# A change to a kernel

A Trainium2 kernel in raw Bass. Each change is traced through the code before it is run; then its result is given, and at the end why.

## The inputs

From the reference program:

~~~python
D_MODEL = 1024
BATCH = 1
SEQ = 1024
DEPTH = 2
CHUNK = 64
HEAD_DIM = 64
N_MIXERS = 2
SWA_Q_HEADS = 16
SWA_KV_HEADS = 4
SWA_WINDOW = 128
SWA_WIN_CHUNKS = SWA_WINDOW // CHUNK
FOX_HEADS = 16
FOX_QBLOCK = 128
D_FF = -(-8 * D_MODEL // (3 * 256)) * 256
ROPE_THETA = 10000.0
RMS_EPS = 1e-6
NEG_INF = -1e30
N_A_LAYERS = (DEPTH + 1) // 2
N_B_LAYERS = DEPTH // 2
kernel_name = "hybrid_swa_sink_fox_trunk"
_drawn_inputs = setup_inputs
def setup_inputs(seed: int = 0) -> dict:
    key = jax.random.key(seed)
    ks = jax.random.split(key, 16)
    f32 = jnp.float32
    D = D_MODEL
    swa_in_w = (SWA_Q_HEADS + 2 * SWA_KV_HEADS) * HEAD_DIM
    fox_in_w = 3 * FOX_HEADS * HEAD_DIM + FOX_HEADS
    x = jax.random.normal(ks[0], (BATCH, SEQ, D), f32)
    norm_mix = 1.0 + 0.05 * jax.random.normal(ks[1], (DEPTH, D), f32)
    norm_ffn = 1.0 + 0.05 * jax.random.normal(ks[2], (DEPTH, D), f32)
    swa_w_in = jax.random.normal(ks[3], (N_A_LAYERS, D, swa_in_w), f32) * D ** -0.5
    swa_sinks = jax.random.normal(ks[4], (N_A_LAYERS, SWA_Q_HEADS), f32)
    swa_w_out = jax.random.normal(ks[5], (N_A_LAYERS, SWA_Q_HEADS * HEAD_DIM, D), f32) * (SWA_Q_HEADS * HEAD_DIM) ** -0.5
    fox_w_in = jax.random.normal(ks[6], (N_B_LAYERS, D, fox_in_w), f32) * D ** -0.5
    fox_f_bias = (jnp.linspace(1.0, 6.0, FOX_HEADS, dtype=f32)[None, :]
                  + 0.1 * jax.random.normal(ks[7], (N_B_LAYERS, FOX_HEADS), f32))
    fox_w_out = jax.random.normal(ks[8], (N_B_LAYERS, FOX_HEADS * HEAD_DIM, D), f32) * (FOX_HEADS * HEAD_DIM) ** -0.5
    ffn_w_gate_up = jax.random.normal(ks[9], (DEPTH, D, 2 * D_FF), f32) * D ** -0.5
    ffn_w_down = jax.random.normal(ks[10], (DEPTH, D_FF, D), f32) * D_FF ** -0.5
    norm_final = 1.0 + 0.05 * jax.random.normal(ks[11], (D,), f32)
    return {"x": x, "norm_mix": norm_mix, "norm_ffn": norm_ffn,
            "swa_w_in": swa_w_in, "swa_sinks": swa_sinks, "swa_w_out": swa_w_out,
            "fox_w_in": fox_w_in, "fox_f_bias": fox_f_bias, "fox_w_out": fox_w_out,
            "ffn_w_gate_up": ffn_w_gate_up, "ffn_w_down": ffn_w_down,
            "norm_final": norm_final}
def setup_inputs(seed=0):
    import zlib
    import numpy as np
    out = dict(_drawn_inputs(seed))
    spreads = {}
    factors = {'swa_sinks': 8.0}
    for name, (base, spread) in spreads.items():
        noise = np.random.default_rng([zlib.crc32(name.encode()), seed]).standard_normal(out[name].shape)
        drawn = base * np.exp(spread * noise) if base else spread * noise
        out[name] = __import__('jax').numpy.asarray(drawn.astype(out[name].dtype))
    for name, factor in factors.items():
        out[name] = (out[name] * factor).astype(out[name].dtype)
    return out
~~~

## The kernel

This version passes the check below. Parts that the changes do not touch are left out, as marked.

~~~python
import numpy as np
from contextlib import ExitStack
import concourse.bass as bass
from concourse import mybir
FP32 = mybir.dt.float32
F32R = mybir.dt.float32r
BF16 = mybir.dt.bfloat16
ALU = mybir.AluOpType
ACT = mybir.ActivationFunctionType
AX = mybir.AxisListType
P = 128
SEQ = 1024
D = 1024
KD = D // P
TT = SEQ // P
HALF = SEQ // 2
HD = 64
CHUNK = 64
SWA_Q, SWA_KV = 16, 4
GQ = SWA_Q // SWA_KV
FOX_H = 16
D_FF = 2816
FT = D_FF // P
FF_GROUPS = (8, 6, 8)
# ... lines 25 to 31 left out
def trunk(nc, x, norm_mix, norm_ffn, swa_w_in, swa_sinks, swa_w_out, fox_w_in, fox_f_bias, fox_w_out,
          w_gate_up, w_down, norm_final, rope, masks, out):
    ctx = ExitStack()
    with ctx:
        base = (nc.sbuf_base + 63) // 64 * 64
# ... lines 37 to 59 stand in the diff
        o_lo = [at(f"o_lo{h}", (188, 156)[h], [P, KD, HALF], F32R) for h in range(2)]
# ... lines 61 to 74 left out
        work_c = at("work_c", 180, [P, SEQ])
# ... lines 76 to 82 stand in the diff
        a_sum = [at(f"a_sum{i}", 48 + 2 * i, [P, KH, P]) for i in range(4)]
# ... lines 84 to 105 left out
        def small(name, shape, dt=FP32):
            size = int(np.prod(shape[1:])) * (2 if dt == BF16 else 4)
            t = nc.alloc_sbuf_tensor_at(name, shape, dt, offset=base + small_at[0], align_bytes=8)
            small_at[0] += (size + 7) // 8 * 8
            assert base + small_at[0] <= nc.sbuf_usable_end
            return t
# ... lines 112 to 123 left out
        psum_l = [small(f"psum_l{i}", [P, GQ]) for i in range(6)]
        sink_e = [small(f"sink_e{i}", [P, GQ]) for i in range(4)]
# ... lines 126 to 132 stand in the diff
        part_lo = [at(f"part_lo{i}", 128 + 4 * i, [P, SEQ], F32R) for i in range(2)]
        wf_raw = at("wf_raw", 184, [P, KD, FOX_H])
# ... lines 135 to 137 left out
        psum = nc.alloc_psum_tensor("psum", [P, 8 * HALF], FP32)
        bank = [psum[:, i * HALF:(i + 1) * HALF] for i in range(8)]
        x_scr = nc.dram_tensor("x_scr", [P, KD, SEQ], FP32).ap()
        fox_qk = [nc.dram_tensor(f"fox_qk_{w}", [2 * FOX_H * HD, SEQ], FP32).ap() for w in ("hi", "lo")]
        fox_v = nc.dram_tensor("fox_v", [FOX_H // 2 * P, TT, P], FP32).ap()
        hid_scr = nc.dram_tensor("hid_scr", [P, FT, SEQ], FP32).ap()
        cum_scr = nc.dram_tensor("cum_scr", [FOX_H, SEQ], FP32).ap()
        def sem(name):
            return ctx.enter_context(nc.semaphore(name))
# ... lines 147 to 153 left out
        ones_ready = sem("ones_ready")
# ... lines 155 to 210 left out
        x_stored = sem("x_stored")
# ... lines 212 to 222 left out
        def wait(eng, s, value):
            if not (isinstance(value, int) and value <= 0):
                eng.wait_ge(s, value)
# ... lines 226 to 260 left out
        def apart(eng):
            eng.nop(nofuse=True)
        block = ctx.enter_context(nc.Block())
        class Attention:
# ... lines 265 to 271 stand in the diff
                self.max_done = sem(f"{name}_max_done")
# ... lines 273 to 277 left out
                self.t_done = sem(f"{name}_t_done")
                self.p_act, self.p_dve = sem(f"{name}_p_act"), sem(f"{name}_p_dve")
                self.pv_done = sem(f"{name}_pv_done")
                self.oh_done = sem(f"{name}_oh_done")
                self.o_free = sem(f"{name}_o_free")
# ... lines 283 to 287 left out
                self.blocks = [[[(0, 0, 1), (1, 0, 2)]], [[(2, 0, 3)], [(3, 0, 4)]]] + \
                    [[[(t, 0, 4)], [(t, 4, t - 3)]] for t in range(4, TT)] if self.fox else [[0]] * TT
# ... lines 290 to 308 stand in the diff
                return self.tiles[s][-1] // 2 if self.fox else s
            def completes(self, s):
                return not self.fox or self.tiles[s][-1] % 2 == 1
        SWA_EARLY = 2
        T_BANKS = (4, 5, 7)
# ... lines 314 to 321 stand in the diff
        N_CONST = 7
# ... lines 323 to 338 stand in the diff
            return slice(e * HD, (e + 1) * HD)
        def fox_w(t):
            return (t + 1) * P
        def fox_at(t):
# ... lines 343 to 352 stand in the diff
            return bank[O_BANK][:, 0:2 * P].rearrange("p (c h q) -> p h c q", c=2, h=2)
        def swa_out(o, u, s):
            return o[s // 4][:, 2 * u:2 * u + 2, s % 4 * P:(s % 4 + 1) * P].rearrange("p h (c q) -> p h c q", c=2)
        def fox_pieces(blocks, tb, p):
            at0, found = 0, []
            for t, k, n in blocks:
                found.append((p[:, k:k + n, t % 2 * P:t % 2 * P + P],
                              tb[:, at0:at0 + n * P].rearrange("p (b q) -> p b q", q=P)))
                at0 += n * P
# ... lines 362 to 371 stand in the diff
                      "fox": fox_w_out[0].rearrange("(k p) n -> p k n", p=P)}
# ... lines 373 to 377 left out
        def _(sp):
            def load_w(c, p, src, n=KD, into=w_raw):
                wait(sp, w_split, c - 1)
                sp.dma_start(into[p][:, 0:n, :], src).then_inc(w_loaded[p], 16)
# ... lines 382 to 385 left out
            def load_out(c0, view, layer):
                sp.wait_ge(mm_done, 2 * (c0 + 1))
                load_a(layer, 0, 0)
# ... lines 389 to 405 stand in the diff
# ... lines 406 to 408 left out
            def swap_keys(i):
# ... lines 410 to 425 stand in the diff
                sp.dma_start(a_raw[q][:, 0, :, :], strip(gu_view[layer], j)).then_inc(a_loaded[q], 16)
                sp.dma_start(a_raw[q][:, 1, :, :], strip(gu_view[layer], FT + j)).then_inc(a_loaded[q], 16)
            def store_hid(layer, j, q):
                sp.wait_ge(hid_done, 2 * (FT * layer + j + 1))
                sp.dma_start(hid_scr[:, bass.ds(j, 1), :], hid_out[q][:, :].unsqueeze(1)).then_inc(hid_stored[q], 16)
            def load_ffn(layer, c0, stored_x):
# ... lines 432 to 475 left out
                for gi, cd, t0, n in d_groups(c0)[1:]:
                    for m in range(KD):
                        load_d(cd, m, t0, n)
                        if gi == 1 and m % 2:
                            if m == 1:
                                sp.wait_ge(mm_done, 2 * cd)
                            load_set(2, m // 2, t0 + n)
            def attention_loads(a):
# ... lines 484 to 499 stand in the diff
                k = 2 if a.fox else 0
# ... lines 501 to 513 stand in the diff
# ... lines 514 to 557 left out
            for p in range(2):
                sp.wait_ge(out_stored[p], 16 * TT // 2)
# ... lines 560 to 568 stand in the diff
                    for i, t in enumerate(a.tiles[s]):
                        sc = score[sl][:, fox_at(t):fox_at(t) + fox_w(t)]
                        last = nc.gpsimd.tensor_tensor(sc, sc, inv_l[sl][:, i:i + 1].to_broadcast([P, fox_w(t)]),
                                                       ALU.mult)
                    last.then_inc(a.norm_done, 1)
                else:
                    sc = swa_score[sl][:, :].rearrange("p (b w) -> p b w", b=4)
                    nc.gpsimd.tensor_tensor(sc, sc, inv_l[sl][:, :].unsqueeze(2).to_broadcast([P, 4, P]),
                                            ALU.mult).then_inc(a.norm_done, 1)
            def pair_norms(a, pi, last):
                for i in range(2 * a.steps):
# ... lines 580 to 591 stand in the diff
                a00, a01 = a_block(q, 0), a_block(q, 1)
                a10, a11 = a_raw[q][:, 1, 0:KH, :], a_block(q, 6)
                for n, (dst, in0, in1, op) in enumerate(((0, a10, a11, ALU.add), (1, a00, a10, ALU.subtract),
                                                         (2, a_sum[0][:, :, :], a00, ALU.subtract),
                                                         (3, a01, a_sum[2][:, :, :], ALU.subtract))):
                    wait(pool, a_low, NP * (r - 1) + 3 + n)
                    wait(pool, a_summed, 4 * r + n)
                    nc.gpsimd.tensor_tensor(a_sum[dst][:, :, :], in0, in1, op).then_inc(a_summed, 1)
# ... lines 600 to 659 left out
        def _(act):
# ... lines 661 to 688 left out
            def value_copy(p, n, into, before=None):
                if before is not None:
                    act.wait_ge(stored[p], before)
                for h in range(2):
                    act.wait_ge(part_t, 2 * n + h + 1)
                    nc.scalar.activation(into[p][:, half(h)], bank[4 + h], ACT.Copy).then_inc(value_high, 1)
            def store_part(p, before, dst, m):
                act.wait_ge(part_low, before + 1)
                for t, d in ((part_hi, dst[0]), (part_lo, dst[1])):
                    act.dma_start(d[bass.ds(m * P, P), :], t[p][:, :].bitcast(FP32)).then_inc(stored[p], 16)
            def store_value(p, m):
                act.wait_ge(value_high, 2 * (SWA_V + m + 1))
# ... lines 701 to 707 stand in the diff
                    for i, t in enumerate(a.tiles[s]):
                        sc = score[sl][:, fox_at(t):fox_at(t) + fox_w(t)]
                        last = nc.scalar.activation(sc, sc, ACT.Exp, bias=neg_max[sl][:, i:i + 1], scale=-1.0,
                                                    accum_out=psum_l[sl][:, i:i + 1])
                    last.then_inc(a.exp_done, 1)
                    return
                for b in range(4):
                    at0 = slice(b * P, (b + 1) * P)
                    nc.scalar.activation(swa_score[sl][:, at0], bank[s % 4][:, at0], ACT.Exp,
                                         bias=neg_max[sl][:, b:b + 1], scale=-SCALE,
                                         accum_out=psum_l[sl][:, b:b + 1] if b < 1 else None)
                nc.scalar.activation(sink_e[sl][:, :], sink_e[sl][:, :], ACT.Exp).then_inc(a.exp_done, 1)
            def probs_high(a, u, e, s):
                g = a.group(s)
                par = g % 2
                if not a.fox and s % 2:
# ... lines 724 to 774 stand in the diff
                apart(act)
# ... lines 776 to 981 left out
        def _(dve):
# ... lines 983 to 1013 left out
            def scale_half(c, h, dst, src):
                dve.wait_ge(mm_done, 2 * c + h + 1)
                V.tensor_tensor(dst[:, half(h)], src, rstd_lin[:, half(h)], ALU.mult).then_inc(evac_done, 1)
# ... lines 1017 to 1021 left out
            def value_strip(c, p, n):
                dve.wait_ge(value_high, 2 * n)
                for h in range(2):
# ... lines 1025 to 1042 stand in the diff
                    return
                V.tensor_reduce(neg_max[sl][:, :], bank[s % 4].rearrange("p (b w) -> p b w", b=4), AX.X, ALU.min)\
                    .then_inc(swa_row, 1)
                row = neg_max[sl][:, :].rearrange("p (c h) -> p c h", c=2)
                sink = sinks[:, 2 * u:2 * u + 2].unsqueeze(1).to_broadcast([P, 2, 2])
                dve.wait_ge(swa_row, 2 * n + 1)
                V.scalar_tensor_tensor(out=row, in0=row, scalar=SCALE, in1=sink, op0=ALU.mult, op1=ALU.min)\
                    .then_inc(swa_row, 1)
                dve.wait_ge(swa_row, 2 * (n + 1))
# ... lines 1052 to 1058 stand in the diff
                    m = len(a.tiles[s])
                    V.reciprocal(inv_l[sl][:, 0:m], psum_l[sl][:, 0:m]).then_inc(a.inv_done, 1)
                else:
                    V.tensor_reduce(psum_l[sl][:, 1:4], swa_score[sl][:, P:4 * P].rearrange("p (b w) -> p b w", b=3),
                                    AX.X, ALU.add).then_inc(a.rows_done, 1)
                    dve.wait_ge(a.rows_done, n + 1)
                    V.tensor_tensor(psum_l[sl][:, :], psum_l[sl][:, :], sink_e[sl][:, :], ALU.add)\
                        .then_inc(a.sum_done, 1)
                    dve.wait_ge(a.sum_done, n + 1)
                    V.reciprocal(inv_l[sl][:, :], psum_l[sl][:, :]).then_inc(a.inv_done, 1)
            def probs_copy(a, u, e, s):
# ... lines 1070 to 1100 stand in the diff
                    if not a.fox and (ahead := a_step(a, pi, i + a.ahead["inverse"], last)):
                        inverse(a, *ahead)
                    probs_copy(a, u, e, s)
                    if ahead := a_step(a, pi, i + a.ahead["scores"], last):
# ... lines 1105 to 1129 stand in the diff
                    dve.wait_ge(mm_done, 2 * c + h + 1)
                    xs = x_t[:, bass.ds(m, 1), half(h)]
                    V.tensor_tensor(xs, bank[2 * p + h].unsqueeze(1), xs, ALU.add).then_inc(evac_done, 1)
# ... lines 1133 to 1406 left out
        def _(pe):
# ... lines 1408 to 1483 left out
            def h_wait(base):
# ... lines 1485 to 1501 stand in the diff
                            ww = min(HALF, w - cc)
                            ps = psum[:, at0 + fox_at(t) + cc:at0 + fox_at(t) + cc + ww]
# ... lines 1504 to 1510 left out
                else:
                    for b in range(4):
                        c = 2 * s + b // 2
                        first = (c - 1) * CHUNK if c % 2 else c * CHUNK
# ... lines 1515 to 1521 left out
                        if c == 0:
                            last = T.matmul(bank[s % 4][:, b * P + CHUNK:(b + 1) * P], ident_bf[:, :], big_bf[:, :],
# ... lines 1524 to 1539 stand in the diff
                        sources = [b * P for b in range(4)]
                    for b, at0 in enumerate(sources):
# ... lines 1542 to 1568 stand in the diff
# ... lines 1569 to 1572 left out
                last.then_inc(a.pv_done, 1)
# ... lines 1574 to 1579 left out
            def out_early(a, i):
                if i < 2 * a.steps - 2:
# ... lines 1582 to 1620 stand in the diff
# ... lines 1621 to 1656 left out
            def ffn(layer, c0, k):
# ... lines 1658 to 1673 left out
                t0 = FT * layer
                for gi, cd, t, n in d_groups(c0):
                    def set_wait(h, i, t=t, gi=gi, n=n):
                        pe.wait_ge(set_low, t0 + t + (i + 1 if gi == 0 else n))
                    mh, ml = set_hi[gi % 2], set_lo[gi % 2]
                    chunk(cd, 0, n, mh, ml, set_wait, w=(dw_hi, dw_lo), order=None if gi else K_ORDER)
# ... lines 1680 to 1686 stand in the diff
                    pe.wait_ge(start_copy, t - 3)
                    pe.wait_ge(h_ready, t - 3)
                for k in range(KD):
                    at0 = t % 4 * D + k * P
                    last = T.transpose(psum[:, at0:at0 + P], start_x[t][:, k * P:(k + 1) * P], ident[:, :])
                last.then_inc(xin_t, 1)
            def start_wait(h, k):
                if k == 0:
                    pe.wait_ge(h_ready, TT if h else TT // 2 + 1)
# ... lines 1696 to 1756 left out
~~~

## The check

Each version is built for the chip and then run in the instruction-level simulator with its race detector on. The run must end, and the outputs must be finite and agree with the reference within bounds. A version can fail by a data race, a semaphore race, a deadlock, NaN or inf, wrong values, a read of memory that it has not written, or a refusal by the build. The simulator fills memory that was never written with NaN and refuses most reads of bytes that still belong to an earlier tile.

## Change 1, to the kernel above

~~~diff
--- before.py
+++ after.py
@@ -37,23 +37,20 @@
         def at(name, kib, shape, dt=FP32):
             return nc.alloc_sbuf_tensor_at(name, shape, dt, offset=base + int(kib * 1024))
         x_t = at("x_t", 0, [P, KD, SEQ])
-        fox_p = [at(f"fox_p{i}", 16 * i, [P, TT, 2 * P]) for i in range(2)]
+        fox_p = [[at(f"fox_p{e}{g}", (6 * e, 12 + 8 * e)[g], [P, (6, TT)[g], 2 * P]) for g in range(2)] for e in range(2)]
         swa_p = [at(f"swa_p{i}", 32 + 2 * i, [P, HALF]) for i in range(2)]
         h_hi = at("h_hi", 32, [P, KD, SEQ], F32R)
         h_lo = at("h_lo", 64, [P, KD, SEQ], F32R)
         x_fin = at("x_fin", 32, [P, KD, SEQ])
         score = [at(f"score{i}", (32, 36, 40, 44, 88, 92)[i], [P, SEQ]) for i in range(6)]
-        fox_values = [at(f"fox_values{i}", 48 + 4 * i, [P, TT, HD]) for i in range(2)]
-        v_low_part = [at(f"v_low_part{i}", 56 + i, [P, 2 * P]) for i in range(2)]
-        joint = [at(f"joint{i}", 58 + i, [P, 2 * P]) for i in range(2)]
         swa_score = [at(f"swa_score{i}", 40 + 2 * i, [P, HALF]) for i in range(4)]
         swa_own = [at(f"swa_own{i}", (136, 48)[i], [P, TT, P]) for i in range(2)]
         swa_crossed = [at(f"swa_crossed{i}", 52 + 4 * i, [P, TT, P]) for i in range(2)]
-        fox_q_hi = [at(f"fox_q_hi{i}", 64 + 12 * i, [P, SEQ], F32R) for i in range(2)]
-        fox_q_lo = [at(f"fox_q_lo{i}", 68 + 12 * i, [P, SEQ], F32R) for i in range(2)]
-        fox_k = [at(f"fox_k{i}", 72 + 12 * i, [P, SEQ], F32R) for i in range(2)]
-        fox_first = [at("fox_first_q_hi", 142, [P, SEQ], F32R), at("fox_first_q_lo", 146, [P, SEQ], F32R),
-                     at("fox_first_k", 150, [P, SEQ], F32R), at("fox_first_v", 160, [P, TT, HD])]
+        fox_loads = [[[at(f"fox_{w}{e}_{n}", k, [P, SEQ], F32R) for w, k in zip(("q_hi", "q_lo", "k"), ks)]
+                      for e, ks in enumerate(heads)] + [at(f"fox_v_{n}", kv, [P, TT, P])]
+                     for n, heads, kv in (("even", ((60, 124, 132), (120, 128, 136)), 52),
+                                          ("odd", ((64, 68, 72), (76, 80, 84)), 48),
+                                          ("first", ((142, 146, 150), (158, 162, 166)), 192))]
         swa_q = at("swa_q", 0, [P, SWA_Q // 2, SEQ])
         swa_keys = at("swa_keys", 120, [P, SWA_KV, SEQ])
         o_hi = [at(f"o_hi{h}", (172, 140)[h], [P, KD, HALF], F32R) for h in range(2)]
@@ -76,7 +73,7 @@
         diag_lin = at("diag", 172, [P, TT, P])
         sq_lin = [at(f"sq_lin{i}", 108 + 2 * i, [P, HALF]) for i in range(2)]
         sq_ffn = [at(f"sq_ffn{i}", 92 + 2 * i, [P, HALF]) for i in range(2)]
-        cum_all = [at(f"cum_all{i}", (136, 60)[i], [P, SEQ]) for i in range(2)]
+        cum_all = [at(f"cum_all{i}", (56, 28, 136)[i], [P, SEQ]) for i in range(3)]
         gate_out = [at(f"gate_out{i}", 4 * i, [P, SEQ]) for i in range(2)]
         hid_out = [at(f"hid_out{i}", 8 + 4 * i, [P, SEQ]) for i in range(2)]
         a_raw = [at(f"a_raw{i}", 32 + 8 * i, [P, 2, KD, P]) for i in range(2)]
@@ -126,7 +123,6 @@
         inv_l = [small(f"inv_l{i}", [P, GQ]) for i in range(6)]
         eps_c = small("eps_c", [P, 1])
         warm = small("warm", [P, 1])
-        no_keys = small("no_keys", [P, P])
         start_ssq = small("start_ssq", [P, TT])
         part_hi = [at(f"part_hi{i}", 120 + 4 * i, [P, SEQ], F32R) for i in range(2)]
         value_part = [at(f"value_part{i}", 120 + 4 * i, [P, SEQ]) for i in range(2)]
@@ -265,7 +261,6 @@
             def __init__(self, name):
                 self.name, self.fox = name, name == "fox"
                 self.units = FOX_H if self.fox else SWA_KV
-                self.qk_dmas, self.v_dmas = 6, 1
                 self.qk_in = [sem(f"{name}_qk_in{e}") for e in range(2)]
                 self.v_in = [sem(f"{name}_v_in{e}") for e in range(2)]
                 self.qk_done = sem(f"{name}_qk_done")
@@ -290,19 +285,21 @@
                 self.fills = [len(b) for b in self.blocks]
                 self.unit_fills = sum(self.fills)
                 self.groups = TT // 2 if self.fox else TT
+                self.total = self.groups * (self.units // 2 if self.fox else self.units)
                 n = 2 * self.unit_fills
                 self.turns = [T_BANKS[i % 3] for i in range(n)]
                 if n % 3 == 1:
                     self.turns[-1] = T_BANKS[1]
-            def count(self, u, s):
-                return self.steps * u + s
+            def count(self, u, e, s):
+                return 2 * self.steps * u + 2 * s + e if self.fox else self.steps * u + s
             def ring(self, e, s):
-                return (self.steps * e + s) % self.rings
-            def fill(self, u, s):
-                return self.unit_fills * u + sum(self.fills[:s])
-            def bank_of(self, u, e, s, j):
-                f = self.fill(u if isinstance(u, int) else e, s) + j
-                n = len(self.turns)
+                return (2 * s + e if self.fox else self.steps * e + s) % self.rings
+            def local(self, e, s):
+                return 2 * sum(self.fills[:s]) + e * self.fills[s] if self.fox else self.unit_fills * e + s
+            def fill(self, u, e, s):
+                return 2 * self.unit_fills * u + self.local(e, s) if self.fox else self.unit_fills * u + s
+            def bank_of(self, e, s, j):
+                f, n = self.local(e, s) + j, len(self.turns)
                 ago = next(d for d in range(1, n) if self.turns[(f - d) % n] == self.turns[f % n])
                 return bank[self.turns[f % n]], ago
             def group(self, s):
@@ -314,8 +311,6 @@
         O_BANK = 6
         swa, fox = Attention("swa"), Attention("fox")
         cum_in = [sem(f"fox_cum_in{e}") for e in range(2)]
-        fox_moved = sem("fox_moved")
-        fox_joined = sem("fox_joined")
         swa_row = sem("swa_row")
         keys_in = [sem(f"keys_in{i}") for i in range(2)]
         v_crossed = [sem(f"v_crossed{i}") for i in range(2)]
@@ -323,16 +318,18 @@
         NEWTON_STEPS = 6
         GATE_STEPS = 16
         def a_step(a, pi, i, last):
-            if i < 2 * a.steps:
-                return 2 * pi + i // a.steps, i // a.steps, i % a.steps
-            return None if last else (2 * pi + 2, 0, i - 2 * a.steps)
+            n = 2 * a.steps
+            if i >= n and last:
+                return None
+            ahead, i = i // n, i % n
+            if a.fox:
+                return pi + ahead, i % 2, i // 2
+            return 2 * (pi + ahead) + i // a.steps, i // a.steps, i % a.steps
         def a_done(a, pi, i, first):
-            if i < 0:
-                return None
             if i == 0:
-                return None if first else (2 * pi - 1, 1, a.steps - 1, pi - 1)
-            e, s = (i - 1) // a.steps, (i - 1) % a.steps
-            return (2 * pi + e, e, s, pi) if a.completes(s) else None
+                return None if first else (pi - 1 if a.fox else 2 * pi - 1, 1, a.steps - 1)
+            u, e, s = a_step(a, pi, i - 1, True)
+            return (u, e, s) if not a.fox or (e and a.completes(s)) else None
         def cols(t, a, n=P):
             return t[:, a:a + n]
         def rows(e):
@@ -343,10 +340,11 @@
             return {1: P, 3: HALF}.get(t, 0)
         def fox_copied(u, f):
             if f < 0:
-                u, f = u - 1, f + fox.unit_fills
-            s = next(s for s in range(fox.steps) if f < sum(fox.fills[:s + 1]))
-            j = f - sum(fox.fills[:s])
-            return (fox.p_dve, (fox.steps - 1) * u + s) if j else (fox.p_act, fox.steps * u + s + 1)
+                u, f = u - 1, f + 2 * fox.unit_fills
+            e, s = next((e, s) for s in range(fox.steps) for e in range(2) if f < fox.local(e, s) + fox.fills[s])
+            if f > fox.local(e, s):
+                return fox.p_dve, 2 * (fox.steps - 1) * u + 2 * (s - 1) + e + 1
+            return fox.p_act, 2 * fox.steps * u + 2 * s + e + 1
         def swa_copied(n):
             return (swa.p_dve, (n + 1) // 2) if n % 2 else (swa.p_act, n // 2 + 1)
         def swa_result():
@@ -362,10 +360,10 @@
             return found
         def swa_k(u, r):
             return swa_keys[rows(r), u // 2 + (0 if r == u % 2 else 2), :]
-        def fox_operands(u, e):
-            if isinstance(u, int) and u == 0:
-                return fox_first
-            return [b[e] for b in (fox_q_hi, fox_q_lo, fox_k, fox_values)]
+        def fox_operands(u, b):
+            return fox_loads[2 if isinstance(u, int) and u == 0 else b]
+        def fox_cum(u, e):
+            return cum_all[2 if isinstance(u, int) and u == 0 and e == 0 else e]
         w_in_view = {"swa": swa_w_in[0].rearrange("(k p) n -> p k n", p=P),
                      "fox": fox_w_in[0].rearrange("(k p) n -> p k n", p=P)}
         w_out_view = {"swa": swa_w_out[0].rearrange("(k p) n -> p k n", p=P),
@@ -389,17 +387,25 @@
                 load_a(layer, 1, 1)
                 for j in range(4, 2 * KD):
                     load_out_w(c0, view, j)
-            def load_qk(a, u, e):
-                hi, lo = fox_qk
-                wait(sp, a.qk_done, a.steps * (u - 1))
-                q_hi, q_lo, k = fox_operands(u, e)[:3]
-                for r in range(2):
-                    sp.dma_start(q_hi[rows(r), :].bitcast(FP32), hi[bass.ds(u * HD, HD), :]).then_inc(a.qk_in[e], 16)
-                    sp.dma_start(k[rows(r), :].bitcast(FP32), fox_qk[r][bass.ds((FOX_H + u) * HD, HD), :])\
-                        .then_inc(a.qk_in[e], 16)
-                    sp.dma_start(q_lo[rows(r), :].bitcast(FP32), lo[bass.ds(u * HD, HD), :]).then_inc(a.qk_in[e], 16)
-                wait(sp, a.max_done, a.steps * (u - 1))
-                sp.dma_start(cum_all[e][:, :], cum_scr[bass.ds(u, 1), :].to_broadcast([P, SEQ])).then_inc(cum_in[e], 16)
+            def load_heads(a, u, b):
+                wait(sp, a.max_done, 2 * a.steps * (u - 1))
+                for e in range(2):
+                    q_hi, q_lo, k = fox_operands(u, b)[e]
+                    for r in range(2):
+                        sp.dma_start(q_hi[rows(r), :].bitcast(FP32), fox_qk[0][bass.ds((2 * u + e) * HD, HD), :])\
+                            .then_inc(a.qk_in[b], 16)
+                        sp.dma_start(k[rows(r), :].bitcast(FP32), fox_qk[r][bass.ds((FOX_H + 2 * u + e) * HD, HD), :])\
+                            .then_inc(a.qk_in[b], 16)
+                        sp.dma_start(q_lo[rows(r), :].bitcast(FP32), fox_qk[1][bass.ds((2 * u + e) * HD, HD), :])\
+                            .then_inc(a.qk_in[b], 16)
+            def load_cum(a, u):
+                for e in range(2):
+                    wait(sp, a.max_done, a.count(u - 1, e, a.steps - 1) + 1)
+                    sp.dma_start(fox_cum(u, e)[:, :], cum_scr[bass.ds(2 * u + e, 1), :].to_broadcast([P, SEQ]))\
+                        .then_inc(cum_in[e], 16)
+            def load_v(a, u, b):
+                wait(sp, a.pv_done, a.groups * (u - 1))
+                sp.dma_start(fox_operands(u, b)[2][:, :, :], fox_v[bass.ds(u * P, P), :, :]).then_inc(a.v_in[b], 16)
             def swap_halves(c):
                 sp.wait_ge(evac_done, 2 * c + 2)
                 wait(sp, c_ready, c)
@@ -410,16 +416,14 @@
                 sp.wait_ge(c_ready, SWA_Q // 2 + i + 1)
                 for r in range(2):
                     sp.dma_start(swa_keys[rows(r), 2 + i, :], swa_keys[rows(1 - r), i, :]).then_inc(keys_in[i], 16)
-            def load_v(a, u, e, pi):
-                wait(sp, a.pv_done, a.groups * (u - 1))
-                sp.dma_start(fox_operands(u, e)[3][:, :, :], fox_v[bass.ds(pi * P, P), :, rows(e)]).then_inc(a.v_in[e], 16)
             def cross_values(i):
                 sp.wait_ge(value_high, 2 * (i + 1))
                 sp.dma_start(swa_crossed[i][rows(0), 1:TT, :], swa_own[i][rows(0), 1:TT, :]).then_inc(v_crossed[i], 16)
                 sp.dma_start(swa_crossed[i][rows(1), 1:TT, :], swa_own[i][rows(1), 0:TT - 1, :]).then_inc(v_crossed[i], 16)
-            def load_unit(a, u, e, pi):
-                load_qk(a, u, e)
-                load_v(a, u, e, pi)
+            def load_pair(a, u, b):
+                load_heads(a, u, b)
+                load_v(a, u, b)
+                load_cum(a, u)
             def load_a(layer, j, q):
                 r = FT * layer + j
                 wait(sp, a_low, NP * (r - 1))
@@ -484,16 +488,18 @@
                 if a.fox:
                     sp.wait_ge(gate_stored, 16)
                     sp.wait_ge(stored[0], 16 * FOX_H + 16)
-                    load_unit(a, 0, 0, 0)
+                    sp.wait_ge(x_stored, 16 * (2 * KD + 1))
+                    load_pair(a, 0, 0)
                 sp.wait_ge(mm_done, 2 * (C_O1 if a.fox else C_O0))
                 if a.fox:
-                    load_qk(a, 1, 1)
+                    load_heads(a, 1, 1)
                     for p in range(2):
                         sp.wait_ge(stored[p], 16 * FOX_H + 16 * FOX_H // 4)
-                    load_v(a, 1, 1, 0)
-                    with sp.Fori(1, a.units // 2) as pi:
-                        for e in range(2):
-                            load_unit(a, 2 * pi + e, e, pi)
+                    load_v(a, 1, 1)
+                    load_cum(a, 1)
+                    with sp.Fori(1, a.units // 4) as i:
+                        for b in range(2):
+                            load_pair(a, 2 * i + b, b)
                 else:
                     for i in range(2):
                         cross_values(i)
@@ -501,13 +507,13 @@
                 for j in range(2, 4):
                     load_out_w(C_O1 if a.fox else C_O0, w_out_view[a.name], j)
                 if a.fox:
-                    sp.wait_ge(a.pv_done, a.groups * a.units - 1)
+                    sp.wait_ge(a.pv_done, a.total - 1)
                 else:
                     sp.wait_ge(a.qk_done, a.steps * a.units)
                 sp.dma_start(x_t[:, 0:2, :], x_scr[:, 0:2, :]).then_inc(x_back[k], 16)
                 for t0, t1 in ((2, 4), (4, 6), (6, KD)):
-                    if a.fox and t0 == 4:
-                        sp.wait_ge(a.pv_done, a.groups * a.units)
+                    if a.fox and t0 == 2:
+                        sp.wait_ge(a.pv_done, a.total)
                     sp.dma_start(x_t[:, t0:t1, :], x_scr[:, t0:t1, :]).then_inc(x_back[k + 1], 16)
             sp.dma_start(ident[:, :], masks[:, 0:P]).then_inc(ident_in, 16)
             for t in range(TT):
@@ -560,9 +566,8 @@
         @block.gpsimd
         def _(pool):
             nc.gpsimd.memset(ones[:, :], 1.0).then_inc(ones_ready, 1)
-            nc.gpsimd.memset(no_keys[:, :], 0.0).then_inc(ones_ready, 1)
             def norm_probs(a, u, e, s):
-                n = a.count(u, s)
+                n = a.count(u, e, s)
                 sl = a.ring(e, s)
                 pool.wait_ge(a.inv_done, n + 1)
                 if a.fox:
@@ -580,12 +585,13 @@
                     if ahead := a_step(a, pi, i + a.ahead["norm"], last):
                         norm_probs(a, *ahead)
             def attention(a):
-                for s in range(a.ahead["norm"]):
-                    norm_probs(a, 0, 0, s)
+                for i in range(a.ahead["norm"]):
+                    norm_probs(a, *a_step(a, 0, i, False))
                 pair_norms(a, 0, False)
                 if a.fox:
-                    with pool.Fori(1, a.units // 2 - 1) as pi:
-                        pair_norms(a, pi, False)
+                    with pool.Fori(0, a.units // 4 - 1) as i:
+                        for d in (1, 2):
+                            pair_norms(a, 2 * i + d, False)
                 pair_norms(a, a.units // 2 - 1, True)
             def weight_sums(r, q):
                 pool.wait_ge(a_loaded[q], 16 * (r - q) + 32)
@@ -701,7 +707,7 @@
                 act.dma_start(fox_v[bass.ds(m * P, P), :, :].rearrange("p t d -> p (t d)"), value_part[p][:, :])\
                     .then_inc(stored[p], 16)
             def exps(a, u, e, s):
-                n = a.count(u, s)
+                n = a.count(u, e, s)
                 sl = a.ring(e, s)
                 act.wait_ge(a.max_done, n + 1)
                 if a.fox:
@@ -724,51 +730,41 @@
                     return
                 wait(act, a.pv_done, a.groups * u + g - 1)
                 blocks = a.blocks[s][0]
-                tb = a.bank_of(u, e, s, 0)[0]
-                act.wait_ge(a.t_done, a.fill(u, s) + 1)
+                tb = a.bank_of(e, s, 0)[0]
+                act.wait_ge(a.t_done, a.fill(u, e, s) + 1)
                 if a.fox:
-                    for dst, src in fox_pieces(blocks, tb, fox_p[par]):
+                    for dst, src in fox_pieces(blocks, tb, fox_p[e][par]):
                         last = nc.scalar.activation(dst, src, ACT.Copy)
                     last.then_inc(a.p_act, 1)
                 else:
                     nc.scalar.activation(swa_p[par][:, :], tb, ACT.Copy).then_inc(a.p_act, 1)
-            def result_high(a, u, e, s, pi):
-                g = a.group(s)
-                pb = bank[O_BANK]
-                if a.fox:
-                    act.wait_ge(fox_joined, a.groups * u + g + 1)
-                    apart(act)
-                    nc.scalar.activation(o_hi[g // 2][rows(e), bass.ds(pi, 1), g % 2 * 2 * P:(g % 2 + 1) * 2 * P],
-                                         joint[g % 2][rows(e), :].unsqueeze(1), ACT.Copy).then_inc(a.oh_done, 1)
-                else:
-                    act.wait_ge(a.pv_done, a.groups * u + g + 1)
-                    nc.scalar.activation(swa_out(o_hi, u, s), swa_result(), ACT.Copy).then_inc(a.oh_done, 1)
-            def move(a, u, e, s, pi):
+            def result_high(a, u, e, s):
                 g = a.group(s)
                 act.wait_ge(a.pv_done, a.groups * u + g + 1)
-                nc.scalar.activation(v_low_part[g % 2][rows(0), :], bank[O_BANK][rows(1), 0:2 * P], ACT.Copy)\
-                    .then_inc(fox_moved, 1)
+                if a.fox:
+                    apart(act)
+                    nc.scalar.activation(o_hi[g // 2][:, bass.ds(u, 1), g % 2 * 2 * P:(g % 2 + 1) * 2 * P],
+                                         bank[O_BANK][:, 0:2 * P].unsqueeze(1), ACT.Copy).then_inc(a.oh_done, 1)
+                else:
+                    nc.scalar.activation(swa_out(o_hi, u, s), swa_result(), ACT.Copy).then_inc(a.oh_done, 1)
             def pair_act(a, pi, first, last):
                 for i in range(2 * a.steps):
                     u, e, s = a_step(a, pi, i, last)
                     probs_high(a, u, e, s)
                     if ahead := a_step(a, pi, i + a.ahead["exps"], last):
                         exps(a, *ahead)
-                    if done := a_done(a, pi, i - 1 if a.fox else i, first):
+                    if done := a_done(a, pi, i, first):
                         result_high(a, *done)
-                    if a.fox and (done := a_done(a, pi, i, first)):
-                        move(a, *done)
                 if last:
-                    if a.fox:
-                        move(a, 2 * pi + 1, 1, a.steps - 1, pi)
-                    result_high(a, 2 * pi + 1, 1, a.steps - 1, pi)
+                    result_high(a, *a_step(a, pi, 2 * a.steps - 1, last))
             def attention(a):
-                for s in range(a.ahead["exps"]):
-                    exps(a, 0, 0, s)
+                for i in range(a.ahead["exps"]):
+                    exps(a, *a_step(a, 0, i, False))
                 pair_act(a, 0, True, False)
                 if a.fox:
-                    with act.Fori(1, a.units // 2 - 1) as pi:
-                        pair_act(a, pi, False, False)
+                    with act.Fori(0, a.units // 4 - 1) as i:
+                        for d in (1, 2):
+                            pair_act(a, 2 * i + d, False, False)
                 pair_act(a, a.units // 2 - 1, False, True)
             def squares(m, g, h):
                 act.wait_ge(sq_used, SQ_USED[g] + 2 * m + h - 1)
@@ -1025,18 +1021,18 @@
                     scale_half(c, h, work_c, bank[2 * p + h])
                 low(c + 2, p)
             def scores(a, u, e, s):
-                n = a.count(u, s)
+                n = a.count(u, e, s)
                 sl = a.ring(e, s)
-                ps = psum[:, s % 2 * SEQ:(s % 2 + 1) * SEQ]
+                ps = psum[:, e * SEQ:(e + 1) * SEQ]
                 dve.wait_ge(a.qk_done, n + 1)
                 if a.fox:
                     if s == 0:
-                        dve.wait_ge(cum_in[e], 8 * (u - e) + 16)
+                        dve.wait_ge(cum_in[e], 16 * u + 16)
                     apart(dve)
                     for i, t in enumerate(a.tiles[s]):
                         here = slice(fox_at(t), fox_at(t) + fox_w(t))
                         last = V.tensor_tensor_reduce(out=score[sl][:, here], in0=ps[:, here],
-                                                      in1=cum_all[e][:, 0:fox_w(t)],
+                                                      in1=fox_cum(u, e)[:, 0:fox_w(t)],
                                                       scale=SCALE, scalar=3.0e38, op0=ALU.add, op1=ALU.min,
                                                       accum_out=neg_max[sl][:, i:i + 1])
                     last.then_inc(a.max_done, 1)
@@ -1052,7 +1048,7 @@
                 V.tensor_tensor(sink_e[sl][:, :].rearrange("p (c h) -> p c h", c=2), row, sink, ALU.subtract)\
                     .then_inc(a.max_done, 1)
             def inverse(a, u, e, s):
-                n = a.count(u, s)
+                n = a.count(u, e, s)
                 sl = a.ring(e, s)
                 dve.wait_ge(a.exp_done, n + 1)
                 if a.fox:
@@ -1070,31 +1066,24 @@
                 g = a.group(s)
                 if a.fox and s:
                     wait(dve, a.pv_done, a.groups * u + g - 1)
-                    dve.wait_ge(a.t_done, a.fill(u, s) + 2)
-                    for dst, src in fox_pieces(a.blocks[s][1], a.bank_of(u, e, s, 1)[0], fox_p[g % 2]):
+                    dve.wait_ge(a.t_done, a.fill(u, e, s) + 2)
+                    for dst, src in fox_pieces(a.blocks[s][1], a.bank_of(e, s, 1)[0], fox_p[e][g % 2]):
                         last = V.tensor_copy(dst, src)
                     last.then_inc(a.p_dve, 1)
                 if not a.fox and s % 2:
                     wait(dve, a.pv_done, a.groups * u + g - 1)
-                    dve.wait_ge(a.t_done, a.fill(u, s) + 1)
-                    V.tensor_copy(swa_p[g % 2][:, :], a.bank_of(u, e, s, 0)[0]).then_inc(a.p_dve, 1)
-            def result_low(a, u, e, s, pi):
+                    dve.wait_ge(a.t_done, a.fill(u, e, s) + 1)
+                    V.tensor_copy(swa_p[g % 2][:, :], a.bank_of(e, s, 0)[0]).then_inc(a.p_dve, 1)
+            def result_low(a, u, e, s):
                 g = a.group(s)
-                pb = bank[O_BANK]
                 dve.wait_ge(a.oh_done, a.groups * u + g + 1)
                 if a.fox:
-                    at0 = (rows(e), bass.ds(pi, 1), slice(g % 2 * 2 * P, (g % 2 + 1) * 2 * P))
-                    V.tensor_tensor(o_lo[g // 2][at0], joint[g % 2][rows(e), :].unsqueeze(1), o_hi[g // 2][at0].bitcast(FP32),
+                    at0 = (slice(None), bass.ds(u, 1), slice(g % 2 * 2 * P, (g % 2 + 1) * 2 * P))
+                    V.tensor_tensor(o_lo[g // 2][at0], bank[O_BANK][:, 0:2 * P].unsqueeze(1), o_hi[g // 2][at0].bitcast(FP32),
                                     ALU.subtract).then_inc(a.o_free, 1)
                 else:
                     V.tensor_tensor(swa_out(o_lo, u, s), swa_result(), swa_out(o_hi, u, s).bitcast(FP32), ALU.subtract)\
                         .then_inc(a.o_free, 1)
-            def join(a, u, e, s, pi):
-                g = a.group(s)
-                dve.wait_ge(fox_moved, a.groups * u + g + 1)
-                wait(dve, a.o_free, a.groups * u + g - 1)
-                V.tensor_tensor(joint[g % 2][rows(e), :], bank[O_BANK][rows(0), 0:2 * P], v_low_part[g % 2][rows(0), :],
-                                ALU.add).then_inc(fox_joined, 1)
             def pair_dve(a, pi, first, last):
                 for i in range(2 * a.steps):
                     u, e, s = a_step(a, pi, i, last)
@@ -1105,25 +1094,22 @@
                         scores(a, *ahead)
                     if a.fox and (ahead := a_step(a, pi, i + a.ahead["inverse"], last)):
                         inverse(a, *ahead)
-                    if done := a_done(a, pi, i - 1 if a.fox else i, first):
+                    if done := a_done(a, pi, i, first):
                         result_low(a, *done)
-                    if a.fox and (done := a_done(a, pi, i, first)):
-                        join(a, *done)
                 if last:
-                    if a.fox:
-                        join(a, 2 * pi + 1, 1, a.steps - 1, pi)
-                    result_low(a, 2 * pi + 1, 1, a.steps - 1, pi)
+                    result_low(a, *a_step(a, pi, 2 * a.steps - 1, last))
             def attention(a):
                 late = a.ahead["scores"] - a.ahead["inverse"]
-                for s in range(a.ahead["scores"]):
-                    if a.fox or s >= SWA_EARLY:
-                        scores(a, 0, 0, s)
-                    if s >= late:
-                        inverse(a, 0, 0, s - late)
+                for i in range(a.ahead["scores"]):
+                    if a.fox or i >= SWA_EARLY:
+                        scores(a, *a_step(a, 0, i, False))
+                    if i >= late:
+                        inverse(a, *a_step(a, 0, i - late, False))
                 pair_dve(a, 0, True, False)
                 if a.fox:
-                    with dve.Fori(1, a.units // 2 - 1) as pi:
-                        pair_dve(a, pi, False, False)
+                    with dve.Fori(0, a.units // 4 - 1) as i:
+                        for d in (1, 2):
+                            pair_dve(a, 2 * i + d, False, False)
                 pair_dve(a, a.units // 2 - 1, False, True)
             def add_strip(c, m, p):
                 for h in range(2):
@@ -1485,17 +1471,17 @@
                 def ready(h, k):
                     pe.wait_ge(h_ready, base + 2 * k + h + 1)
                 return ready
-            def qk(a, u, e, s):
-                n = a.count(u, s)
-                at0 = s % 2 * SEQ
+            def qk(a, u, e, s, b=0):
+                n = a.count(u, e, s)
+                at0 = e * SEQ
                 wait(pe, a.max_done if a.fox else a.exp_done, n - (1 if a.fox else 3))
                 if s == 0 and not a.fox:
                     pe.wait_ge(c_ready, SWA_Q // 2 + u // 2 + 1)
                     pe.wait_ge(keys_in[u // 2], 32)
-                if s == 0 and a.fox:
-                    pe.wait_ge(a.qk_in[e], 8 * a.qk_dmas * (u - e + 2))
+                if s == 0 and e == 0 and a.fox:
+                    pe.wait_ge(a.qk_in[b], 96 * (u - b + 2))
                 if a.fox:
-                    q_hi, q_lo, key = fox_operands(u, e)[:3]
+                    q_hi, q_lo, key = fox_operands(u, b)[e]
                     for t in a.tiles[s]:
                         qs, w = slice(t * P, (t + 1) * P), fox_w(t)
                         for cc in range(0, w, HALF):
@@ -1524,16 +1510,15 @@
                                             start=True, stop=True)
                 last.then_inc(a.qk_done, 1)
             def transposes(a, u, e, s):
-                n = a.count(u, s)
+                n = a.count(u, e, s)
                 sl = a.ring(e, s)
                 pe.wait_ge(a.norm_done, n + 1)
                 for j, blocks in enumerate(a.blocks[s]):
-                    f = a.fill(u, s) + j
-                    tb, ago = a.bank_of(u, e, s, j)
+                    tb, ago = a.bank_of(e, s, j)
                     if a.fox:
-                        wait(pe, *fox_copied(u, sum(a.fills[:s]) + j - ago))
+                        wait(pe, *fox_copied(u, a.local(e, s) + j - ago))
                     else:
-                        wait(pe, *swa_copied(f - ago))
+                        wait(pe, *swa_copied(n - ago))
                     if a.fox:
                         sources = [fox_at(t) + (k + b) * P for t, k, n in blocks for b in range(n)]
                     else:
@@ -1542,27 +1527,27 @@
                         last = T.transpose(tb[:, b * P:(b + 1) * P], (score if a.fox else swa_score)[sl][:, at0:at0 + P],
                                            ident[:, :])
                     last.then_inc(a.t_done, 1)
-            def pv(a, u, e, s, pi):
+            def pv(a, u, e, s, b=0):
                 g = a.group(s)
                 par, t = g % 2, a.tiles[s][-1]
                 pb = bank[O_BANK]
                 if a.fox:
                     for j in range(a.fills[s]):
-                        pe.wait_ge(*fox_copied(u, sum(a.fills[:s]) + j))
-                else:
-                    pe.wait_ge(*swa_copied(a.count(u, s)))
-                wait(pe, fox_joined if a.fox else a.o_free, a.groups * u + g)
+                        pe.wait_ge(*fox_copied(u, a.local(e, s) + j))
+                else:
+                    pe.wait_ge(*swa_copied(a.count(u, e, s)))
+                wait(pe, a.o_free, a.groups * u + g)
                 if g == 0 and not a.fox:
                     pe.wait_ge(v_crossed[u // 2], 32)
                 if g == 0 and a.fox:
-                    pe.wait_ge(a.v_in[e], 8 * a.v_dmas * (u - e + 2))
+                    pe.wait_ge(a.v_in[b], 8 * (u - b + 2))
                 if a.fox:
-                    p, v = fox_p[par], fox_operands(u, e)[3]
-                    if t == 1:
-                        T.matmul(pb[rows(1), 0:P], v[:, 1, :], no_keys[:, :], start=True, stop=True)
+                    v = fox_operands(u, b)[2]
                     for k in range(t + 1):
                         cs = slice(0 if k < t else P, 2 * P)
-                        last = T.matmul(pb[rows(k % 2), cs], v[:, k, :], p[:, k, cs], start=k < 2, stop=k >= t - 1)
+                        for r in range(2):
+                            last = T.matmul(pb[rows(r), cs], v[:, k, rows(r)], fox_p[r][par][:, k, cs],
+                                            start=k == 0, stop=k == t)
                 else:
                     for cc in range(2):
                         v = (swa_crossed if cc == 0 and s else swa_own)[u // 2]
@@ -1582,39 +1567,40 @@
                     return
                 if i == 2 * a.steps - 2:
                     pe.wait_ge(w_split, (C_O1 if a.fox else C_O0) + 1)
-                pe.wait_ge(a.o_free, a.groups * (a.units - (2 if a.fox else 1)))
+                pe.wait_ge(a.o_free, a.total - a.groups)
                 pe.wait_ge(a.exp_done, a.steps * a.units - 1)
                 out_first(a, 0, range(2) if i == 2 * a.steps - 2 else range(2, early_tiles(a)), True)
             def early_tiles(a):
                 return KD - (1 if a.fox else 2)
-            def pair_pe(a, pi, first, last):
+            def pair_pe(a, pi, first, last, b=0):
                 for i in range(2 * a.steps):
                     u, e, s = a_step(a, pi, i, last)
                     transposes(a, u, e, s)
                     if last:
                         out_early(a, i)
                     if ahead := a_step(a, pi, i + a.ahead["qk"], last):
-                        qk(a, *ahead)
+                        qk(a, *ahead, (b if i + a.ahead["qk"] < 2 * a.steps else 1 - b))
                     if done := a_done(a, pi, i, first):
-                        pv(a, *done)
+                        pv(a, *done, (b if i else 1 - b))
                 if last:
-                    pv(a, 2 * pi + 1, 1, a.steps - 1, pi)
+                    pv(a, *a_step(a, pi, 2 * a.steps - 1, last), b)
             def attention(a):
                 pe.wait_ge(const_ready, 4)
                 pe.wait_ge(evac_done, 2 * (C_O1 if a.fox else C_O0))
                 pe.wait_ge(rstd_ready, 6 if a.fox else 2)
-                for s in range(a.ahead["qk"]):
-                    if a.fox or s >= SWA_EARLY:
-                        qk(a, 0, 0, s)
+                for i in range(a.ahead["qk"]):
+                    if a.fox or i >= SWA_EARLY:
+                        qk(a, *a_step(a, 0, i, False))
                 pair_pe(a, 0, True, False)
                 if a.fox:
-                    with pe.Fori(1, a.units // 2 - 1) as pi:
-                        pair_pe(a, pi, False, False)
-                pair_pe(a, a.units // 2 - 1, False, True)
+                    with pe.Fori(0, a.units // 4 - 1) as i:
+                        for d in (1, 2):
+                            pair_pe(a, 2 * i + d, False, False, d % 2)
+                pair_pe(a, a.units // 2 - 1, False, True, 1)
             def out_projection(a, c0, k, layer):
                 pe.wait_ge(w_split, c0 + 2)
                 out_first(a, 1, range(early_tiles(a)), True)
-                pe.wait_ge(a.o_free, a.groups * a.units)
+                pe.wait_ge(a.o_free, a.total)
                 for m in range(2):
                     out_first(a, m, range(early_tiles(a), KD), False).then_inc(mm_done, 2)
                 for j in range(2, 2 * KD):
@@ -1680,7 +1666,7 @@
                     chunk(cd + 1, 1, n, mh, ml, w=(dw_hi, dw_lo))
                     linear_rest(cd, KD // 2, n, mh, ml, w=(dw_hi, dw_lo))
             pe.wait_ge(ident_in, 16)
-            pe.wait_ge(ones_ready, 2)
+            pe.wait_ge(ones_ready, 1)
             for t in range(TT):
                 pe.wait_ge(xin_loaded[t], 16)
                 if t >= 4:
~~~

### Trace

1. Hunks in order.
- Allocations: `fox_p` becomes 2 heads × 2 parities at 0–6, 12–20, 6–12 and 20–28 KiB. `fox_loads` has even, odd and first sets. `cum_all` moves to 56, 28 and 136. `joint`, `v_low_part` and `no_keys` go.
- `Attention`: `total` and `local` are new, `count` and `fill` now take e, `ring` and `bank_of` change; `fox_moved` and `fox_joined` go.
- `a_step`, `a_done`, `fox_copied`: heads of a pair interleave, i → e = i%2, s = i//2.
- SP: `load_heads`, `load_cum`, `load_v`, `load_pair`, and a new `x_stored` wait.
- Pool: one memset fewer; Pool, ACT, DVE and PE loops run `Fori(0, units//4-1)` with d = 1, 2.
- ACT and DVE: results come straight from bank 6 on 128 partitions.
- PE: QK halves by e, PV in two column halves, `b` selects the buffer set, `ones_ready` 1.

2. Counts. Fox blocks give steps = 6, fills 1,2,2,2,2,2 = 11, groups by s: 0,1,2,2,3,3. `count` = 12u+2s+e, so consecutive i give consecutive n. Pairs are 0, then i = 0..2 giving 1..6, then 7: eight pairs. SP loads 0, 1, then `Fori(1, 4)` × b = 2..7. `total` = 4·8 = 32 for fox and 8·4 = 32 for SWA. For SWA, `a_step` and `a_done` reduce to the old values: u = 2·pi + i//8.

3. Transpose banks. n = 22 turns, 22%3 = 1, so `turns[-1]` = 5. f = 0 (bank 4) looks back to 18, ago 4; f = 1 (bank 5) to 21, ago 2; f = 2 (bank 7) to 20, ago 4. No lookback lands in its own step. `fox_copied(0, -4)` gives u = -1, f = 18: (e,s) = (0,5), j = 0, p_act -12+10+0+1 = -1, so no wait. In pair 1, f = 0 waits p_act 12+(-12+10+1) = 11, right for step (0,5) of pair 0. For j = 1, `10u + 2(s-1)+e+1` counts ten DVE copies a pair, as `if a.fox and s` makes them. In `transposes`, `n` inside the list comprehension is local, so SWA's `n - ago` keeps the count. Closed.

4. `fox_p` size and reuse. Parity 0 holds groups 0 and 2; group 2 ends with t = 5, piece (5,4,2), k ≤ 5: six tiles suffice. Parity 1 ends at k = 7 of eight. Is an unwritten corner read? `cs = slice(0 if k < t else P, 2 * P)` reads only the right half at k = t, and the even tile t-1 has written left halves k ≤ t-1. Reuse waits `pv_done >= 4u+g-1`, which means group g-2 is finished. Is head 0 covered when PV waits only for e = 1? p_act and p_dve rise in step order, so e = 1's count includes e = 0 and, for group 2, s = 2. Closed.

5. PV. `a_done` fires after i-1 = 1, 3, 7, 11 (e = 1, s = 0, 1, 3, 5): four groups. Two accumulations interleave in bank 6, `pb[rows(0)]` and `pb[rows(1)]`, each with `start=k == 0`. Could one start clear the other's bits? The Trainium skill's PSUM page makes the zero region bank × written quadrants; 64 rows are quadrants 0–1 and 2–3, so they are independent. Its rule against same-bank writes concerns row tiles; both use all 128 contraction rows and are different column tiles. Right columns add to bits set at k = 0. Head e lands on partitions 64e in `o_hi[..., u]`, matching the `fox_v` halves that were loaded before by `rows(e)`.

6. Bank 6 handover. ACT waits pv_done 4u+g+1, DVE waits oh_done, and PE's next start waits `o_free, 4u+g`. Only one engine touches the bank at a time. Operand shapes are [128,1,256] on both sides; PSUM is read as fp32 by ACT and as one PSUM input by DVE.

7. Score banks and ring. `at0 = e * SEQ` and wait max_done n-1 covers step n-2, the same half. Score slot n mod 6: does DVE overwrite before the transposes of n-6 finish, now that two s = 0 steps in a row skip its t_done wait? `scores(n)` waits qk_done n+1, and PE issues QK(n) after transposes(n-Q), whose matmuls complete in program order. That covers n-6 if Q ≤ 6. The values of `ahead` are left out, so this closes only under that condition.

8. First loads. Pair 0: 142–154, 158–170, v 192–196. `o_hi[1]` u = 0 is 140–142 and `o_lo[1]` u = 0 is 156–158, just below them. u = 1 writes 142–144 and 158–160 after pair 0's QK, known through max_done and oh_done. `o_lo[0]` reaches 192 at u = 2, after pair 0's PV. Whether another projection buffer sits at 158–170 or 192–196 is in omitted lines.

9. Even set: 60, 124, 132, 120, 128, 136, v 52. Score slots are 32–48 and 88–96, odd 48–52 and 64–88, cum 56–60 and 28–32: disjoint. `fox_k1_even` at 136 covers `cum_all[2]`, but pair 2 waits max_done 12, the last score of pair 0. Parts at 120–136 are stored before SP passes its stored waits of 320. Could output weights loaded during attention occupy 120–140? The same loads run during SWA attention, when `swa_keys` and `swa_own` fill 120–140.

10. Pair 1 heads 2 and 3 come from strip 1 and its key strip, yet `load_heads(a, 1, 1)` precedes the stored[1] wait. Unordered DRAM read? `mm_done 2*C_O1` follows all value chunks. `value_strip` waits `value_high, 2 * n`, and `value_copy` into part 1's bytes has a `stored[p]` wait available through `before`. Reuse of that buffer by value strip 1 must follow the stores, and later matmuls follow its evacuations. The exact call is omitted; the printed chain agrees. Pair 0's heads 0 and 1 share the strip that head 0 used.

11. `cum_all[1]` at 28–32 lies in `x_t`. The new wait `x_stored 16*(2*KD+1)` orders the DMA after the stores. Its producers are omitted, so whether 17 arrive by then cannot be shown. Later: pair u+1, e waits `count(u, e, 5)+1`, the last read of that buffer (for u+1 = 1: 11 and 12). cum_in is 16u+16 with one DMA per pair.

12. DMA counts: 12 × 16 = 192 per set; u = 0, 1, 2 with b = 0, 1, 0 need 192, 192, 384 = `96*(u-b+2)`. v needs 16, 16, 32. A refill follows max_done 12(u-1) and pv_done 4(u-1), so fills of one semaphore never overlap. PE passes b = d%2, 1-b for QK past 12 and for PV at i = 0: correct sets.

13. Cycles. DVE `result_low` at i waits PV(i), as the old `join` did; `scores(i+ahead)` is issued before it. cum for pair u+1 waits scores that precede its own use on DVE. No cycle appears.

14. Tail. `x_t[:, 0:2]` is 0–8 KiB, reloaded at pv_done 31; the last group uses only 12–28. The rest waits 32. `out_early` waits o_free 28 = pairs 0..6, tiles 0..6. `ones_ready` 1 meets the single memset, and nothing printed reads `no_keys`.

15. No fault is found. The riskiest new access is the early load of `cum_all[1]` over `x_t`, closed by `sp.wait_ge(x_stored, 16 * (2 * KD + 1))`; then the first set at 192, closed for its known tenants by PV of pair 0 before `o_lo` slot 2. The remaining doubt is omitted allocations and `ahead`. The forecast is a pass.

Verdict before the run: it passes the check (chance of passing: 77 in 100).

### Result

The version read memory that it had not written, or went out of bounds.

~~~text
RuntimeError: Attempt to read data for sbuf tensor fox_v_even_79 (id: 36) accessed memory that's potentially conflicting with
  - h_hi_56 (line 38, 
~~~

## Trying a fix

The message, cut after `line 38,`, reports a read of `fox_v_even_79` (id 36), 52–56 KiB, over bytes of `h_hi_56` (32–64). The last PV of pair 0 is issued at i = 0 of pair 1, where `pe.Fori` passes `2 * i + d`. `a_done` returns u = `2 * i + 0`, equal to 0 at run time but not a Python int. The changed `fox_operands` therefore selects `fox_loads[0]`, while `load_pair(a, 0, 0)` filled only the first set. Step 12 checked b but not this static test. Previously the carried head was 1, outside `fox_first`. Pair 0's values must lie where the loop reads them. Using the even value tile for every pair, loaded after `mm_done` frees `h_hi`, needs no peeled iteration or extra DMA. Q, K and cum of pair 0 are read only by static calls.

~~~diff
--- before.py
+++ after.py
@@ -48,8 +48,8 @@
         swa_crossed = [at(f"swa_crossed{i}", 52 + 4 * i, [P, TT, P]) for i in range(2)]
         fox_loads = [[[at(f"fox_{w}{e}_{n}", k, [P, SEQ], F32R) for w, k in zip(("q_hi", "q_lo", "k"), ks)]
-                      for e, ks in enumerate(heads)] + [at(f"fox_v_{n}", kv, [P, TT, P])]
+                      for e, ks in enumerate(heads)] + ([at(f"fox_v_{n}", kv, [P, TT, P])] if kv else [])
                      for n, heads, kv in (("even", ((60, 124, 132), (120, 128, 136)), 52),
                                           ("odd", ((64, 68, 72), (76, 80, 84)), 48),
-                                          ("first", ((142, 146, 150), (158, 162, 166)), 192))]
+                                          ("first", ((142, 146, 150), (158, 162, 166)), None))]
         swa_q = at("swa_q", 0, [P, SWA_Q // 2, SEQ])
         swa_keys = at("swa_keys", 120, [P, SWA_KV, SEQ])
@@ -406,5 +406,5 @@
             def load_v(a, u, b):
                 wait(sp, a.pv_done, a.groups * (u - 1))
-                sp.dma_start(fox_operands(u, b)[2][:, :, :], fox_v[bass.ds(u * P, P), :, :]).then_inc(a.v_in[b], 16)
+                sp.dma_start(fox_loads[b][2][:, :, :], fox_v[bass.ds(u * P, P), :, :]).then_inc(a.v_in[b], 16)
             def swap_halves(c):
                 sp.wait_ge(evac_done, 2 * c + 2)
@@ -490,7 +490,9 @@
                     sp.wait_ge(stored[0], 16 * FOX_H + 16)
                     sp.wait_ge(x_stored, 16 * (2 * KD + 1))
-                    load_pair(a, 0, 0)
+                    load_heads(a, 0, 0)
+                    load_cum(a, 0)
                 sp.wait_ge(mm_done, 2 * (C_O1 if a.fox else C_O0))
                 if a.fox:
+                    load_v(a, 0, 0)
                     load_heads(a, 1, 1)
                     for p in range(2):
@@ -1543,5 +1545,5 @@
                     pe.wait_ge(a.v_in[b], 8 * (u - b + 2))
                 if a.fox:
-                    v = fox_operands(u, b)[2]
+                    v = fox_loads[b][2]
                     for k in range(t + 1):
                         cs = slice(0 if k < t else P, 2 * P)
~~~

Every PV of pair 0, static or carried into the loop, now reads the even tile. Its load follows `mm_done 2*C_O1`, which already guards `fox_v_odd` at 48–52 inside `h_hi`. `v_in[0]` still counts 16 then 32, and pair 2's refill waits for `pv_done` 4, so all four groups have read it. No cycle appears, since PE produces `mm_done` before attention. The remaining risk is a later fault that this read hid, in left-out allocations or the output projection. Chance of passing: 83 in 100.

The patched version passed the check.

The run confirms the cure: the carried group now reads the tile that its load filled. The even value tile does not serve every pair, as the text before the run put it: `fox_loads[b][2]` takes the even tile for the even pairs, pair 0 included, and the odd tile for the odd pairs. It was not run on a chip. What the patch gives up is that pair 0's value load may no longer be issued before `mm_done` reaches `2 * C_O1`. `fox_operands` and `fox_cum` keep the type test, safe while their pair 0 uses stay static. Removing the first set's value tensor was not tested alone.

## Why change 1 failed

The deciding rule is the check's: most reads of bytes that still belong to an earlier tile are refused, and this matmul's read of its values is one of them. No wait stood in the way. `pv` waits on `v_in` only at `g == 0`, and the carried group has g = 3. The first load into the even tile was pair 2's, and it waits for `pv_done` 4, the count that this very PV completes. Before the change the carried unit was `2 * pi - 1`, an odd head, which never used the first set. By the code a chip would take whatever bytes lay at 52–56 KiB, inside `h_hi`, as the values for query tiles 6 and 7 of heads 0 and 1 (not run).

The trace in hindsight. Step 12 went wrong: "PE passes b = d%2, 1-b for QK past 12 and for PV at i = 0: correct sets." It checked the parity of b and the semaphore counts, and assumed that the first set would still be chosen for pair 0's carried-over group. Asking whether `pi - 1` at d = 1 is a Python int would have shown otherwise. The count of 16 could not reveal it: pair 0's group 0 met that wait with the load into the first set, and group 3 asks for no `v_in` count of its own.

Step 8 took all of pair 0's PV to read the tensor at 192, while group 3 did not; its order before the `o_lo[0]` write at u = 2 still holds. Step 11 slips without consequence: for pair 1 the count 11 is the last score of head 0 of pair 0, which reads `cum_all[2]` and not `cum_all[0]`, the buffer being loaded. Step 15's "No fault is found" and its forecast of a pass fall with step 12. The two accesses that it called riskiest, `cum_all[1]` and the first set at 192, are not the fault. In the patched version the tensor at 192 is gone, and the early load of `cum_all[1]` stands as it was.

To carry over. When a buffer is chosen by testing whether an index is a Python int, evaluate that test for work carried from a peeled first trip into a runtime loop, where the same index value arrives as an expression. A matching semaphore count does not show that the awaited load filled the tensor being read.
